# A change to a kernel

A Trainium2 kernel in Tile. Each change is traced through the code before it is run; then its result is given, and at the end why.

## The inputs

From the reference program:

~~~python
D_MODEL = 1024
BATCH = 1
SEQ = 1024
DEPTH = 1
GRID_W = 64
CTX_LEN = 256
N_MIXERS = 3
N_MOD = 6
NORM_EPS = 1e-6
FFN_HIDDEN = ((8 * D_MODEL + 3 * 256 - 1) // (3 * 256)) * 256
S5_GROUP_CH = 16
S5_GROUPS = D_MODEL // S5_GROUP_CH
S5_STATE = 64
SSD_D_INNER = 2 * D_MODEL
SSD_HEADDIM = 64
SSD_HEADS = SSD_D_INNER // SSD_HEADDIM
SSD_GROUPS = 8
SSD_HPG = SSD_HEADS // SSD_GROUPS
SSD_STATE = 128
SSD_CONV = 5
SSD_CHUNK = 128
SSD_BC_DIM = 2 * 2 * SSD_GROUPS * SSD_STATE
SSD_CONV_DIM = SSD_D_INNER + SSD_BC_DIM
SSD_IN_DIM = SSD_D_INNER + SSD_CONV_DIM + 2 * SSD_HEADS
NA_HEADS = 16
NA_HEAD_DIM = D_MODEL // NA_HEADS
NA_ROWS = 8
NA_COLS = 16
N_S5 = (DEPTH + N_MIXERS - 1) // N_MIXERS
N_SSD = (DEPTH + N_MIXERS - 2) // N_MIXERS
N_NA = (DEPTH + N_MIXERS - 3) // N_MIXERS
kernel_name = "hybrid_s5_ssd_natten_prefix_dit"
F32 = jnp.float32
~~~

The reference program's inputs, by name, type and shape:

~~~text
x: float32 [1, 1024, 1024]
c: float32 [1, 1024]
ctx: float32 [1, 256, 1024]
c_ctx: float32 [1024]
ada_w: float32 [1, 1024, 6144]
ada_b: float32 [1, 6144]
norm_mix: float32 [1, 1024]
norm_ffn: float32 [1, 1024]
norm_final: float32 [1024]
ffn_w1: float32 [1, 1024, 2816]
ffn_w3: float32 [1, 1024, 2816]
ffn_w2: float32 [1, 2816, 1024]
s5_lam_re: float32 [1, 2, 64, 64]
s5_lam_im: float32 [1, 2, 64, 64]
s5_log_step: float32 [1, 2, 64]
s5_b_re: float32 [1, 2, 64, 64, 16]
s5_b_im: float32 [1, 2, 64, 64, 16]
s5_c_re: float32 [1, 2, 64, 16, 64]
s5_c_im: float32 [1, 2, 64, 16, 64]
s5_d: float32 [1, 1024]
s5_w_glu: float32 [1, 1024, 1024]
s5_b_glu: float32 [1, 1024]
ssd_w_in: float32 [0, 1024, 8256]
ssd_conv_w: float32 [0, 5, 6144]
ssd_conv_b: float32 [0, 6144]
ssd_dt_bias: float32 [0, 2, 32]
ssd_a_log: float32 [0, 2, 32]
ssd_d: float32 [0, 32]
ssd_norm: float32 [0, 2048]
ssd_w_out: float32 [0, 2048, 1024]
na_w_qkv: float32 [0, 1024, 3072]
na_w_o: float32 [0, 1024, 1024]
na_rpb: float32 [0, 16, 15, 31]
~~~

## The kernel

This version passes the check below. Parts that the changes do not touch are left out, as marked.

~~~python
import math
from contextlib import ExitStack
import numpy as np
import concourse.bass as bass
import concourse.tile as tile
from concourse import mybir
F32 = mybir.dt.float32
R32 = mybir.dt.float32r
I32 = mybir.dt.int32
AF = mybir.ActivationFunctionType
OP = mybir.AluOpType
AX = mybir.AxisListType
P = 128
D = 1024
# ... lines 15 to 18 left out
T = 8
G = 64
HC = 16
# ... lines 22 to 30 left out
def s5_ffn_kernel(tc, a, out):
    nc = tc.nc
    V, S, E, PE, SY = nc.vector, nc.scalar, nc.gpsimd, nc.tensor, nc.sync
    ctx = ExitStack()
    with ctx:
        ctx.enter_context(tc.manual_schedule())
        sb = ctx.enter_context(tc.tile_pool(name="sb", bufs=1))
        def region(tag, kb, dt=F32):
            return sb.tile([P, int(kb * 256)], dt, tag=tag, name=tag)
        def view(reg, kb, shape, parts=P):
            off = int(round(kb * 256))
            n = int(np.prod(shape))
            v = reg[:parts, off:off + n]
            if len(shape) > 1:
                names = "abcdef"[:len(shape)]
                v = v.rearrange(f"p ({' '.join(names)}) -> p {' '.join(names)}",
                                **{k: d for k, d in zip(names, shape)})
            return v
        R0 = region("r0", 7)
        RA = region("ra", 80.5)
        RU1, RU2 = region("ru1", 25), region("ru2", 15)
        C01, C23 = region("c01", 32), region("c23", 32)
        RXa, RXc = region("rxa", 8), region("rxc", 8)
        def bc(ap, axis, n):
            sh = list(ap.shape)
            sh.insert(axis, n)
            return ap.unsqueeze(axis).to_broadcast(sh)
        def tt(o, x, y, op, eng=V):
            eng.tensor_tensor(out=o, in0=x, in1=y, op=op)
        def stt(o, x, s, y, op0, op1, eng=V):
            eng.scalar_tensor_tensor(out=o, in0=x, scalar=s, in1=y, op0=op0, op1=op1)
        def ts(o, x, s1, op0, s2=None, op1=None, eng=V):
            if op1 is None:
                eng.tensor_scalar(out=o, in0=x, scalar1=s1, scalar2=None, op0=op0)
            else:
                eng.tensor_scalar(out=o, in0=x, scalar1=s1, scalar2=s2, op0=op0, op1=op1)
        MUL, ADD, SUB = OP.mult, OP.add, OP.subtract
        pos = [0.0]
        def small(shape, parts=P):
            v = view(R0, pos[0], shape, parts)
# ... lines 71 to 83 stand in the diff
        PSTR = RA.ap[0][0]
        def slots(s0, s1, swap=False):
            return bass.AP(tensor=RA.tensor, offset=RA.offset + s0 * P + (G if swap else 0),
                           ap=[[PSTR, P], [-G if swap else G, 2], [(s1 - s0) * P + 32, 2], [1, 32]])
        UB = [view(RU1 if b < 5 else RU2, 5 * b if b < 5 else 5 * (b - 5), [8, 160]) for b in range(8)]
        def Ug(g):
            return UB[g // 8][:, g % 8]
        YA, YB = view(RU1, 0, [3, T, 256]), view(RU2, 0, [T, 256])
        def Yq(q):
            return YA[:, q] if q < 3 else YB
        CL = [view(C01, 0, [2, 16, 8, HC]), view(C01, 16, [2, 16, 8, HC]),
              view(C23, 0, [2, 16, 8, HC]), view(C23, 16, [2, 16, 8, HC])]
        psA = tc.tile_pool(name="psA", bufs=1, space=bass.MemoryType.PSUM, reuse_waits="tile")
        pA = psA.__enter__()
        def pw(shape=(4, P)):
# ... lines 99 to 128 stand in the diff
        ts(k1, lst, LOG2E, MUL, MAGIC, ADD)
        tt(k2, lre, lre, MUL)
        ts(k1, k1, MAGIC, SUB, -127.0, OP.max)
        tt(k3, lim, lim, MUL)
        ts(k1, k1, 127.0, OP.min)
        tt(k2, k2, k3, ADD)
        stt(r1, k1, -LN2H, lst, MUL, ADD)
# ... lines 136 to 166 left out
        for j in range(5, 0, -1):
            stt(sn, sn, SC[j], u2, ADD, MUL)
            stt(cs, cs, CC[j + 1], u2, ADD, MUL)
        stt(sn, sn, 1.0, r2, ADD, MUL)
        stt(cs, cs, CC[1], u2, ADD, MUL)
# ... lines 172 to 179 stand in the diff
        stt(qi, pp, 1.0, q1, ADD, MUL)
        tt(pr, pr, q2, ADD)
        tt(r1, qi, lim, MUL)
        ts(PW[:, 0, 0], pr, 1.0, ADD)
        tt(r2, pr, lre, MUL)
        tt(sn, qi, lre, MUL)
        tt(cs, pr, lim, MUL)
        tt(r1, r1, r2, ADD)
# ... lines 188 to 190 left out
        def cmul(o, x, y, m, eng, tmp):
            a_, b_ = tmp[:, 0, :m], tmp[:, 1, :m]
            yr, yi = (bc(bc(y[:, i], 1, 2), 1, m) for i in range(2))
            tt(a_, x, yr, MUL, eng)
            tt(b_, x[:, :, ::-1], yi, MUL, eng)
            tt(o[:, :, 0], a_[:, :, 0], b_[:, :, 0], SUB, eng)
            tt(o[:, :, 1], a_[:, :, 1], b_[:, :, 1], ADD, eng)
        cmul(PW[:, 1:2], PW[:, 0:1], PW[:, 0], 1, V, cva)
        cmul(CP[:, 1:2], CP[:, 0:1], PW[:, 0], 1, V, cva)
        cmul(PW[:, 3:4], PW[:, 1:2], PW[:, 1], 1, V, cva)
        cmul(CP[:, 2:4], CP[:, 0:2], PW[:, 1], 2, V, cva)
        cmul(CP[:, 4:8], CP[:, 0:4], PW[:, 3], 4, V, cva)
# ... lines 203 to 209 stand in the diff
            sl = slice(64 * d, 64 * d + 64)
# ... lines 211 to 236 stand in the diff
        def bl_mul(hb):
            b, d = divmod(hb, 2)
# ... lines 239 to 245 stand in the diff
        def bl_tr(hb):
            b, d = divmod(hb, 2)
            t1 = BLt[hb % 2][0]
            for j in range(2):
                pt = pw()
                for i in range(4):
# ... lines 252 to 306 stand in the diff
            tt(uc, ctxT[:, gs], bc(rsc, 1, 8), MUL, E)
            tt(uc, uc, bc(cols[:, 1, 1, gs], 2, 32), MUL, E)
            tt(uc, uc, bc(cols[:, 1, 0, gs], 2, 32), ADD, E)
        def u_lat(b):
            for g4 in (2 * b, 2 * b + 1):
                pt = pw()
                for i in range(4):
                    PE.transpose(pt[:, i], X[:, 4 * g4 + i].rearrange("p s h -> p (s h)"), ident)
# ... lines 315 to 321 left out
        def sums(hb):
            b, d = divmod(hb, 2)
            for j in range(4):
                w = Win[(2 * hb + j // 2) % 8]
                pp_ = pw([512])
                pv = pp_[:, 0:320].rearrange("p (r c) -> p r c", r=2)
                for ri in range(2):
                    for gp in range(2):
                        i = 2 * (j % 2) + gp
# ... lines 331 to 350 stand in the diff
        for hb in range(16):
            sums(hb)
# ... lines 353 to 543 stand in the diff
        def gt(k, half):
            pt = pe8([4, P])
            for i in range(4):
                PE.transpose(pt[:, i], Yq(k // 2)[:, 4 * half + i, (k % 2) * P:(k % 2) * P + P], ident)
            h_, l_ = GH[half]
            S.copy(h_[:, :, k], pt)
# ... lines 550 to 570 stand in the diff
        GH[1] = (view(GR, 0, [4, 8, P]), view(GR, 16, [4, 8, P]))
        WR = [(view(GR, 32 + 16 * i, [8 * 256]), view(GR, 40 + 16 * i, [8 * 256])) for i in range(2)]
        W2R = [(view(GR, 64 + 8 * i, [D]), view(GR, 68 + 8 * i, [D])) for i in range(2)]
        BGh, BGl, ones2 = view(GR, 72, [D], parts=1), view(GR, 76, [D], parts=1), view(GR, 64, [P], parts=1)
        x2 = view(C23, 0, [T, D])
        for h in range(4):
            SY.dma_start(x2[:, 2 * h:2 * h + 2], xr[:, 2 * h:2 * h + 2])
# ... lines 578 to 580 left out
        S.copy(ones2, epsc[0:1, 1:2].to_broadcast([1, P]))
        def split(raw, hl):
            S.copy(hl[0], raw)
            tt(hl[1], raw, hl[0].bitcast(F32), SUB)
        def load_glu(cq):
            SY.dma_start(wraw.rearrange("p (k n) -> p k n", k=8),
                         a["w_glu"][:, cq * 256:(cq + 1) * 256].rearrange("(k p) n -> p k n", p=P))
# ... lines 588 to 594 stand in the diff
        def gh_(s):
            h_, l_ = GH[s // 4]
            return h_[:, s % 4], l_[:, s % 4]
        sg = [view(RU2, 8 + i, [256]) for i in range(2)]
        jk = view(RU2, 10, [256])
        ui = [0]
        def glu_unit(cq, s):
            wH, wL = (w.rearrange("p (k n) -> p k n", k=8) for w in WR[cq % 2])
            cs_ = slice(cq * 256, cq * 256 + 256)
            h_, l_ = gh_(s)
# ... lines 605 to 628 left out
        def h2t(s, pool):
            def xb(k):
                return Yq(k // 2)[:, s, (k % 2) * P:(k % 2) * P + P]
            h_, l_ = gh_(s)
            for kk in range(2):
                pt = pool([4, P])
                for i in range(4):
                    PE.transpose(pt[:, i], xb(4 * kk + i), ident)
                for i in range(4):
                    k = 4 * kk + i
                    if i % 2:
                        ts(xb(k), pt[:, i], mod2[:, 1, k:k + 1], MUL, mod2[:, 0, k:k + 1], ADD)
                    else:
                        S.activation(xb(k), pt[:, i], AF.Identity, bias=mod2[:, 0, k:k + 1], scale=mod2[:, 1, k:k + 1])
            hv = YA[:, :, s].rearrange("p q (k n) -> p q k n", k=2)
            h6, l6 = (t[:, 0:6].rearrange("p (q k) n -> p q k n", k=2) for t in (h_, l_))
            S.copy(h6, hv)
            tt(l6, hv, h6.bitcast(F32), SUB)
            hv = YB[:, s].rearrange("p (k n) -> p k n", k=2)
            S.copy(h_[:, 6:8], hv)
            tt(l_[:, 6:8], hv, h_[:, 6:8].bitcast(F32), SUB)
# ... lines 650 to 652 left out
        for cq in range(4):
            if cq < 3:
                load_glu(cq + 1)
            for s in range(T):
# ... lines 657 to 662 left out
                if cq == 3 and s >= 5:
                    h2t(s - 5, pe8)
        rms_half(1)
        h2t(3, pe8)
        psE.__exit__(None, None, None)
        psF = tc.tile_pool(name="psF", bufs=1, space=bass.MemoryType.PSUM, reuse_waits="tile")
        pF = psF.__enter__()
# ... lines 670 to 701 stand in the diff
                    pd = pf([512])
                    ns = slice(512 * n, 512 * n + 512)
                    cs_ = slice(s * P, s * P + P)
                    for i, ft in enumerate(fts):
                        ghh, ghl = gr[ft % NG]
                        wH, wL = W2R[ft % 2]
# ... lines 708 to 714 left out
        NFb = view(RXa, 0, [D])
        SY.dma_start(NFb, a["norm_final"].to_broadcast([P, D]))
        junk2 = view(RXc, 0, [D])
        def fin(s):
            S.activation(junk2, x2[:, s], AF.Square, accum_out=fss[:, s:s + 1])
            S.activation(frs[:, s:s + 1], fss[:, s:s + 1], AF.Sqrt, bias=epsc[:, 0:1], scale=1.0 / D)
            V.reciprocal(frs[:, s:s + 1], frs[:, s:s + 1])
# ... lines 722 to 739 stand in the diff
            if 2 * p + 2 < NFT:
                up(2 * p + 2, 0)
                up(2 * p + 2, 1)
            down([2 * p, 2 * p + 1], p == NFT // 2 - 1)
# ... lines 744 to 748 left out
def layouts(i):
    f = {k: np.asarray(v) for k, v in i.items()}
    c = np.ascontiguousarray
    a = {}
    ident = np.eye(P, dtype=np.float32)
    blk = np.kron(np.eye(8, dtype=np.float32), np.ones((HC, HC), np.float32))
    pat = np.tile(np.eye(HC, dtype=np.float32), (8, 1))
# ... lines 756 to 785 stand in the diff
    a["w13"] = c(w.transpose(3, 2, 0, 1, 4))
    a["w2"] = c(f["ffn_w2"][0])
    a["norm_final"] = c(f["norm_final"].reshape(1, D))
    return a
# ... lines 790 to 802 left out
~~~

## The check

Each version is built for the chip and then run in the instruction-level simulator with its race detector on. The run must end, and the outputs must be finite and agree with the reference within bounds. A version can fail by a data race, a semaphore race, a deadlock, NaN or inf, wrong values, a read of memory that it has not written, or a refusal by the build. The simulator fills memory that was never written with NaN and refuses most reads of bytes that still belong to an earlier tile. Tile gives a tile its slot at its first write; tiles of one tag take their slots in the order in which the code first writes them, while other ready work may be reordered; a deadlock over slots is found when the kernel is built. The race detector takes semaphore waits and drains, with what follows from them, as order. Queue order serves between TensorE's matmuls and transposes, except in the row-tile case below; on another engine it does not order a compute instruction's write after an earlier compute instruction's read, whatever the distance. It also counts as data races, when nothing orders them, two engines on one PSUM bank and 32-partition quadrant, reads included; two matmuls from different row tiles of one tiling mode into one bank and quadrant; and two Pool instructions in which different Q7 cores both read or both write the same 16 partitions, the cores being counted from each operand's start partition. A wait on an engine's compute instruction covers its earlier compute instructions. Most reads of SBUF or PSUM bytes last written under another tensor's name are refused, padding included.

## Change 1, to the kernel above

~~~diff
--- before.py
+++ after.py
@@ -71,13 +71,20 @@
             pos[0] += int(np.prod(shape)) / 256
             assert pos[0] <= 7, pos[0]
             return v
-        ident, blk, pat, sgn = small([P]), small([P]), small([HC]), small([4])
+        cpk = small([2 * P + P + HC + 4 + T + 16 + 16])
+        ident, blk, sel = (cpk[:, i * P:(i + 1) * P] for i in range(3))
+        o_ = 3 * P
+        pat, sgn, msk = cpk[:, o_:o_ + HC], cpk[:, o_ + HC:o_ + HC + 4], cpk[:, o_ + HC + 4:o_ + HC + 12]
+        sc2 = cpk[:, o_ + HC + 12:o_ + HC + 28].rearrange("p (k r) -> p k r", r=2)
+        dcol = cpk[:, o_ + HC + 28:o_ + HC + 44]
+        modb = small([6, T])
+        nrm = small([2, T])
         cols = small([2, 2, G])
-        LL, LI = small([2, 2, G]), small([2, G])
-        st2 = small([2, G])
+        LS = small([2, 3, G])
         KD = small([4, 4, HC])
-        sc2, scs, dcol = small([8, 2]), small([8, 2]), small([16])
-        ss, rstd, rsc, mod2, epsc = small([T]), small([T]), small([32]), small([2, 8]), small([2])
+        scs = small([8, 2])
+        ss, rstd, rsc, mod2, epsc = small([T]), small([T]), small([32]), small([2, T]), small([2])
+        mcol = small([4, T])
         ssq, ss2, rt = small([T, 4]), small([T]), small([T])
         fss, frs = small([T]), small([T])
         ST = view(RA, 0, [161, 2, 2, 32])
@@ -99,30 +106,32 @@
             return pA.tile([P] + list(shape), F32, tag="w", name="pw", bufs=4)
         lamp = view(RU2, 0, [3, P])
         SY.dma_start(lamp, a["lam"])
-        S.dma_start(sc2, a["c2"])
-        cpk = R0[:, 0:P + P + HC + 4]
         S.dma_start(cpk, a["cpk"])
-        S.dma_start(dcol, a["dcol"])
-        GN = view(RXc, 0, [3, HC], parts=64)
-        S.dma_start(GN, a["gn"])
-        BXY = view(C01, 0, [2, P, HC])
-        for d in range(2):
-            SY.dma_start(BXY[:, :, d * 64:(d + 1) * 64], a["bxy"][:, :, d * 64:(d + 1) * 64])
+        S.dma_start(modb, a["modb"])
+        S.dma_start(nrm, a["nrm"])
+        BXY = view(C01, 0, [2, 2, 2, 32, HC])
+        for h in range(2):
+            SY.dma_start(BXY[:, h], a["bxy"][:, h])
         X = view(RA, 0, [G, T, HC])
         xr = a["x"].rearrange("(c s) d -> c s d", s=T)
         for h in range(4):
             SY.dma_start(X[:, 16 * h:16 * h + 16], a["xg"][:, 16 * h:16 * h + 16])
-        ctxT = view(RA, 32, [G, 32])
-        SY.dma_start(ctxT, a["ctxT"])
         stage = [view(RA, 48 + 8 * i, [2048]) for i in range(4)]
         adaw = a["ada_w"]
         for k in range(4):
             SY.dma_start(stage[k], adaw[k * P:(k + 1) * P, 0:2048])
+        ctxT = view(RA, 32, [G, 32])
+        SY.dma_start(ctxT, a["ctxT"])
         def t_(i):
             return view(RU2, 1.5 + 0.5 * i, [P])
         V.memset(epsc[:, 0:1], EPS)
         V.memset(epsc[:, 1:2], 1.0)
         S.activation(scs, sc2, AF.Silu)
+        junk = view(RA, 40, [2048])
+        for s in range(T):
+            S.activation(junk[:, :D].rearrange("p (g h) -> p g h", h=HC), X[:, :, s], AF.Square,
+                         accum_out=ss[:, s:s + 1])
+        S.activation(rstd, ss, AF.Sqrt, bias=epsc[:, 0:1], scale=1.0 / D)
         lre, lim, lst = lamp[:, 0], lamp[:, 1], lamp[:, 2]
         dt, al, be, k1, k2, k3, r1, p1, r2, u2, sn, cs, q1, q2, pw2, kp, rp, pp, pw3 = [t_(i) for i in range(19)]
         E7 = [1 / 5040, 1 / 720, 1 / 120, 1 / 24, 1 / 6, 0.5, 1.0]
@@ -172,8 +181,13 @@
         stt(q2, sn, -2.0, sn, MUL, MUL)
         stt(q1, cs, 1.0, sn, ADD, MUL)
         ts(q1, q1, 2.0, MUL)
-        PW = view(RU1, 0, [9, 2, P])
-        CP = view(RU1, 9, [T, 2, P])
+        PW = view(RU1, 0, [12, 2, P])
+        CP = view(RU1, 12, [T, 2, P])
+        LTa = pA.tile([P, 512], F32, tag="r0", name="lta")
+        LTb = pA.tile([P, 512], F32, tag="r1", name="ltb")
+        st1, st2 = (t[:, 384:512].rearrange("p (r d g) -> p r d g", r=2, d=2) for t in (LTa, LTb))
+        LQ = [t.rearrange("p (r e) -> p r e", e=G) for t in (LTa[:, 0:192], LTa[:, 192:384], LTb[:, 0:192], LTb[:, 192:384])]
+        LQ.append(LS[:, 1])
         cva, cvb = view(C23, 0, [2, 4, 2, P]), view(C23, 16, [2, 4, 2, P])
         pr, qi = u2, PW[:, 0, 1]
         stt(pr, q2, 1.0, pp, ADD, MUL)
@@ -203,7 +217,8 @@
         cmul(PW[:, 2:3], PW[:, 1:2], PW[:, 0], 1, E, cvb)
         cmul(PW[:, 4:7], PW[:, 0:3], PW[:, 3], 3, E, cvb)
         cmul(PW[:, 7:8], PW[:, 3:4], PW[:, 3], 1, E, cvb)
-        cmul(PW[:, 8:9], PW[:, 7:8], PW[:, 7], 1, E, cvb)
+        for p in range(7, 11):
+            cmul(PW[:, p + 1:p + 2], PW[:, p:p + 1], PW[:, p], 1, E, cvb)
         LB = view(C23, 8, [2, T, P])
         LC = view(RXa, 0, [2, T, P])
         for d in range(2):
@@ -211,26 +226,20 @@
             cp_ = CP[:, ::-1, :, sl] if d == 0 else CP[:, :, :, sl]
             S.copy(LB[:, 0, :, sl], cp_[:, :, 0])
             ts(LB[:, 1, :, sl], cp_[:, :, 1], sgn[:, 0:1], MUL)
-        junk = view(RA, 40, [2048])
-        for s in range(T):
-            S.activation(junk[:, :D].rearrange("p (g h) -> p g h", h=HC), X[:, :, s], AF.Square,
-                         accum_out=ss[:, s:s + 1])
-        sqc = junk.rearrange("p (g c) -> p g c", c=32)
-        S.activation(sqc, ctxT, AF.Square)
-        S.activation(rstd, ss, AF.Sqrt, bias=epsc[:, 0:1], scale=1.0 / D)
-        pss = pw([512])
-        for i in range(4):
-            PE.matmul(pss, blk, junk[:, i * 512:(i + 1) * 512], start=i == 0, stop=i == 3)
         for d in range(2):
             sl = slice(64 * d, 64 * d + 64)
             pc = PW[:, 0:8, :, sl] if d == 0 else PW[:, 7::-1, :, sl]
             S.activation(LC[:, 0, :, sl], pc[:, :, 0], AF.Copy, scale=sgn[:, 1:2])
             S.activation(LC[:, 1, :, sl], pc[:, :, 1], AF.Copy, scale=-1.0)
-        for gp in range(2):
-            pv = PW[64 * gp:64 * gp + 64, 7:9].rearrange("p k r (d g) -> p (k r) d g", d=2)
-            S.copy(LL[64 * gp:64 * gp + 64].rearrange("p k r (d g) -> p (k r) d g", d=2), pv[:, :, :, gp::2])
-        S.activation(LI[:, 0], LL[:, 0, 1], AF.Copy, scale=-1.0)
-        S.copy(LI[:, 1], LL[:, 0, 1])
+        for p in range(5):
+            for gp in range(2):
+                o = LQ[p][64 * gp:64 * gp + 64]
+                v = PW[64 * gp:64 * gp + 64, 7 + p].rearrange("p r (d g) -> p r d g", d=2)[:, :, :, gp::2]
+                S.copy(o[:, 0::2].rearrange("p r (d g) -> p r d g", d=2), v)
+                S.activation(o[:, 1].rearrange("p (d g) -> p d g", d=2), v[:, 1], AF.Copy, scale=-1.0)
+        S.copy(LS[:, 0], LQ[0])
+        sqc = junk.rearrange("p (g c) -> p g c", c=32)
+        S.activation(sqc, ctxT, AF.Square)
         BLt = [(view(C01, 16 + 8 * i, [8, T, HC]), view(C01, 20 + 8 * i, [8, T, HC])) for i in range(2)]
         Win = [view(C23, 2 * i, [4, P]) for i in range(4)] + [view(C23, 16 + 2 * i, [4, P]) for i in range(4)]
         BB = view(C23, 24, [2, G, HC])
@@ -239,7 +248,7 @@
             es = slice(64 * d + 8 * b, 64 * d + 8 * b + 8)
             for i in range(2):
                 l_ = bc(LB[:, i, :, es].rearrange("p s g -> p g s"), 3, HC)
-                tt(BLt[hb % 2][i], bc(BXY[:, i, es], 2, T), l_, MUL)
+                tt(BLt[hb % 2][i], bc(BXY[:, b // 4, i, d, 8 * (b % 4):8 * (b % 4) + 8], 2, T), l_, MUL)
         def bl_add(hb):
             t1, t2 = BLt[hb % 2]
             tt(t1, t1, t2, ADD, E)
@@ -252,55 +261,43 @@
                     PE.transpose(pt[:, i], t1[:, 4 * j + i].rearrange("p s h -> p (s h)"), ident)
                 S.copy(Win[(2 * hb + j) % 8], pt)
             S.copy(BB[:, d, 8 * b:8 * b + 8], t1[:, :, 7 if d == 0 else 0])
-        rows = [pA.tile([P, 512], F32, tag=f"r{i}", name="row") for i in range(4)]
+        pc = pA.tile([P, 2, T, 2], F32, tag="r3", name="pc")
+        PE.matmul(pc, ident, bc(modb[:, 0:2], 3, 2), start=True, stop=False)
         def ada1(k):
             st = stage[k % 4]
             if k >= 4:
                 SY.dma_start(st, adaw[k * P:(k + 1) * P, 0:2048])
-            for i in range(4):
-                PE.matmul(rows[i][:2], scs[:, k], st[:, i * 512:(i + 1) * 512], start=k == 0, stop=k == 7)
+            for j in range(16):
+                PE.matmul(pc[:, j // 8, j % 8], st[:, j * P:(j + 1) * P], scs[:, k], start=False, stop=k == 7 and j == 15)
         def bl_make(hb):
             if hb < 16:
                 bl_mul(hb)
                 bl_add(hb)
-        bl_make(0)
-        bl_make(1)
         V.reciprocal(rstd, rstd)
         for s in range(T):
             ts(X[:, :, s], X[:, :, s], rstd[:, s:s + 1], MUL)
-        V.tensor_reduce(rsc, pss.rearrange("p (g c) -> p c g", c=32), AX.X, ADD)
-        S.activation(rsc, rsc, AF.Sqrt, bias=epsc[:, 0:1], scale=1.0 / D)
-        V.reciprocal(rsc, rsc)
+        bl_make(0)
+        bl_make(1)
         for hb in range(4):
             ada1(2 * hb)
             ada1(2 * hb + 1)
             bl_tr(hb)
             bl_make(hb + 2)
-        RW = view(RU1, 17, [G, 2, HC], parts=2)
-        GM = view(RXc, 0.25, [2, 2, HC], parts=64)
-        GD = view(RXc, 1, [4, T, HC], parts=64)
+        pss = pw([512])
         for i in range(4):
-            g0 = 32 * (i % 2)
-            o = RW[:, g0:g0 + 32, i // 2]
-            r_ = rows[i][:2].rearrange("r (g h) -> r g h", h=HC)
-            if i % 2:
-                V.tensor_copy(o, r_)
-            else:
-                S.copy(o, r_)
-        for r in range(2):
-            SY.dma_start(GM[:, r].rearrange("g b h -> g (b h)"), RW[r:r + 1].rearrange("o g b h -> o g (b h)"))
-        tt(GM, GM, bc(GN[:, 0:2], 1, 2), ADD)
-        stt(GM[:, :, 1], GM[:, :, 1], 1.0, bc(GN[:, 2], 1, 2), ADD, MUL)
-        V.tensor_copy(GD, bc(GM.rearrange("p a b h -> p (a b) h"), 2, T))
-        pcol = pw([4, G])
-        for i in range(4):
-            PE.transpose(pcol[:, i], GD[:, i].rearrange("p s h -> p (s h)"), ident[:64, :64])
-        V.tensor_copy(cols.rearrange("p r b g -> p (r b) g"), pcol)
+            PE.matmul(pss, blk, junk[:, i * 512:(i + 1) * 512], start=i == 0, stop=i == 3)
+        V.tensor_reduce(rsc, pss.rearrange("p (g c) -> p c g", c=32), AX.X, ADD)
+        S.activation(rsc, rsc, AF.Sqrt, bias=epsc[:, 0:1], scale=1.0 / D)
+        V.reciprocal(rsc, rsc)
+        cb = view(RXc, 0, [2, 2, T])
+        mx = view(RXc, 1, [2, 2, G])
+        V.tensor_copy(cb[:, :, 0], pc[:, 0].rearrange("p j r -> p r j"))
+        stt(cb[:, :, 1], pc[:, 1].rearrange("p j r -> p r j"), 1.0, bc(nrm[:, 0], 1, 2), ADD, MUL)
+        tt(mx.rearrange("p r b (j g) -> p (r b j) g", g=T), bc(cb.rearrange("p r b j -> p (r b j)"), 2, T), bc(msk, 1, 32), MUL)
+        pcol = pw([2, 2, G])
+        PE.matmul(pcol, sel, mx, start=True, stop=True)
+        V.tensor_copy(cols, pcol)
         stt(KD.rearrange("p q g h -> p (q g) h"), bc(pat, 1, 16), 1.0, bc(dcol, 2, HC), MUL, MUL)
-        LT = pA.tile([P, 3, 2, G], F32, tag="r3", name="LT")
-        S.copy(LT[:, 0], bc(LL[:, 1, 0], 1, 2))
-        S.activation(LT[:, 1, 0], LL[:, 1, 1], AF.Copy, scale=-1.0)
-        S.copy(LT[:, 1, 1], LL[:, 1, 1])
         def u_ctx(b):
             uc = UB[b][:, :, 0:32]
             gs = slice(8 * b, 8 * b + 8)
@@ -331,20 +328,33 @@
                         PE.matmul(pv[64 * gp:64 * gp + 64, ri], w[:, i, 64 * ri:64 * ri + 64],
                                   Ug(8 * b + 2 * j + gp), start=True, stop=True)
                 S.copy(ST[:, 0:160, :, d, 4 * b + j].rearrange("p j r -> p r j"), pv)
-        def rot(dst, src, e0, eng, tmps):
+        def rot(dst, src, lq, e0, eng, tmps, out=None):
             n, ne = dst.shape[1], dst.shape[3]
             ta, tb = (t[:, :2 * n * ne].rearrange("p (s r e) -> p s r e", r=2, e=ne) for t in tmps)
-            tt(ta, src, bc(bc(LL[:, 0, 0, e0:e0 + ne], 1, 2), 1, n), MUL, eng)
-            tt(tb, src[:, :, ::-1], bc(LI[:, :, e0:e0 + ne], 1, n), MUL, eng)
+            tt(ta, src, bc(bc(lq[:, 0, e0:e0 + ne], 1, 2), 1, n), MUL, eng)
+            tt(tb, src[:, :, ::-1], bc(lq[:, 1:3, e0:e0 + ne], 1, n), MUL, eng)
             tt(dst, dst, ta, ADD, eng)
-            tt(dst, dst, tb, ADD, eng)
-        ptmp = {E: [view(RXc, 3 + 2.5 * i, [640]) for i in range(2)],
-                V: [view(C01, 16 + 2.5 * i, [640]) for i in range(2)]}
+            tt(out if out is not None else dst, dst, tb, ADD, eng)
+        ptmp = {V: [view(RXc, i, [256]) for i in range(2)], E: [view(RXc, 2 + i, [256]) for i in range(2)]}
+        ttmp = [[view(C01, 8 * h + 2 * i, [512]) for i in range(2)] for h in range(2)]
         def pair(hb, eng):
             b, d = divmod(hb, 2)
-            ev, od = ST[:, 0:160:2, :, d, 4 * b:4 * b + 4], ST[:, 1:160:2, :, d, 4 * b:4 * b + 4]
-            src, dst = (ev, od) if d == 0 else (od, ev)
-            rot(dst, src, 32 * d + 4 * b, eng, ptmp[eng])
+            gs = slice(4 * b, 4 * b + 4)
+            o, i = (33, 32) if d == 0 else (96, 97)
+            rot(ST[:, o:o + 63:2, :, d, gs], ST[:, i:i + 63:2, :, d, gs],
+                LQ[0] if eng is V else LS[:, 0], 32 * d + 4 * b, eng, ptmp[eng])
+        def ctx_tree(h):
+            gs = slice(16 * h, 16 * h + 16)
+            for p in range(5):
+                w = 2 << p
+                for d in range(2):
+                    o, i = (w - 1, w // 2 - 1) if d == 0 else (0, w // 2)
+                    rot(ST[:, o:32:w, :, d, gs], ST[:, i:32:w, :, d, gs], LQ[p], 32 * d + 16 * h, V, ttmp[h],
+                        ST[:, 160:161, :, 1, gs] if p == 4 and d == 1 else None)
+        Cs = [view(RXc, 4, [2, 2, 16, HC]), view(RXc, 0, [2, 2, 16, HC])]
+        def cs_load(q):
+            S.dma_start(Cs[q % 2], a["cxy"][:, :, :, 16 * q:16 * q + 16])
+        cs_load(0)
         for b in range(8):
             u_ctx(b)
             u_lat(b)
@@ -353,191 +363,191 @@
             if hb < 12:
                 bl_tr(hb + 4)
                 bl_make(hb + 6)
-            if 1 <= hb < 15:
-                pair(hb - 1, E)
-        pair(14, V)
-        pair(15, E)
-        Cs = view(RXc, 0, [2, 2, 16, HC])
-        ct = view(RXc, 4, [8, T, HC])
-        KX = view(RA, 8, [4, 15, HC])
-        KQ = view(RA, 0, [16, P])
-        BB3 = view(RA, 12, [2, 16, HC])
-        kf = [pA.tile([P, 4, 112], F32, tag=f"r{d}", name="kf") for d in range(2)]
-        k0 = pA.tile([P, 4, HC], F32, tag="r2", name="k0")
-        for z in (kf[0], kf[1], k0):
-            V.memset(z, 0.0)
-        def cl_gen(q, eng):
-            SY.dma_start(Cs, a["cxy"][:, :, :, 16 * q:16 * q + 16])
+            if hb >= 1:
+                pair(hb - 1, E if hb % 2 else V)
+            if hb == 9:
+                ctx_tree(0)
+        pair(15, V)
+        cs_load(1)
+        ctx_tree(1)
+        KQ = view(RA, 0, [8, P])
+        KX = view(RA, 4, [4, 15, HC])
+        BB3 = view(RA, 7.75, [2, 16, HC])
+        Csg = view(RA, 9.75, [2, 16, HC])
+        ctE = view(RA, 11.75, [4, T, HC])
+        kt = pA.tile([P, 2, 240], F32, tag="r2", name="kt")
+        V.memset(kt, 0.0)
+        def cl_gen(q, eng, ct):
+            n = ct.shape[1]
             for d in range(2):
-                for hf in range(2):
-                    es = slice(64 * d + 16 * q + 8 * hf, 64 * d + 16 * q + 8 * hf + 8)
-                    o = CL[q][:, d, 8 * hf:8 * hf + 8]
-                    def l_(i):
-                        return bc(LC[:, i, :, es].rearrange("p s g -> p g s"), 3, HC)
+                for g0 in range(0, 16, n):
+                    es = slice(64 * d + 16 * q + g0, 64 * d + 16 * q + g0 + n)
+                    o = CL[q][:, d, g0:g0 + n]
                     for i, dst in enumerate((o, ct)):
-                        cs_ = Cs[:, i, d, 8 * hf:8 * hf + 8]
-                        tt(dst, bc(cs_, 2, T), l_(i), MUL, eng)
+                        tt(dst, bc(Cs[q % 2][:, i, d, g0:g0 + n], 2, T),
+                           bc(LC[:, i, :, es].rearrange("p s g -> p g s"), 3, HC), MUL, eng)
                     tt(o, o, ct, ADD, eng)
-            S.activation(Cs[:, 0], Cs[:, 0], AF.Copy, scale=sgn[:, 1:2])
         def bb(q, d, gl):
             return BB[:, d, 16 * q + gl] if q < 3 else BB3[:, d, gl]
-        def k_zero(q):
-            for gq in range(4):
-                for gi in range(4):
-                    gl = gi * 4 + gq
+        def k_mats(q):
+            S.activation(Csg, Cs[q % 2][:, 0], AF.Copy, scale=sgn[:, 1:2])
+            for hq in range(2):
+                for g_ in range(2):
+                    for gi in range(4):
+                        gq = 2 * hq + g_
+                        gl = gi * 4 + gq
+                        kv = kt[32 * gi:32 * gi + HC, g_]
+                        tp = (0, 32 * gi)
+                        PE.matmul(kv[:, 112:128], ident[:, 32 * gi:32 * gi + HC], KD[:, q, gq], start=True, stop=False, tile_position=tp)
+                        for d in range(2):
+                            PE.matmul(kv[:, 112:128], bb(q, d, gl), Csg[:, d, gl], start=False, stop=d == 1, tile_position=tp)
+                        PE.matmul(kv[:, 0:112], bb(q, 1, gl), CL[q][:, 1, gl, 1:8], start=True, stop=True, tile_position=tp)
+                        PE.matmul(kv[:, 128:240], bb(q, 0, gl), CL[q][:, 0, gl, 0:7], start=True, stop=True, tile_position=tp)
+                S.copy(KX[:, 2 * hq:2 * hq + 2].rearrange("p g t h -> p g (t h)"), kt)
+        def windows(h8):
+            for s in range(T):
+                for g2 in range(2):
+                    gi = 2 * h8 + g2
+                    SY.dma_start(
+                        KQ[s * HC:(s + 1) * HC, 4 * g2:4 * g2 + 4],
+                        KX[32 * gi:32 * gi + 16, :, 7 - s:15 - s].rearrange("p g t h -> p g (t h)"))
+        def intra(q, h8):
+            pis = []
+            for g4 in range(2):
+                pi = pw([4, T, HC])
+                for i in range(4):
+                    PE.matmul(pi[:, i].rearrange("p t h -> p (t h)"), Ug(16 * q + 8 * h8 + 4 * g4 + i)[:, 32:160],
+                              KQ[:, 4 * g4 + i], start=True, stop=True)
+                pis.append(pi)
+            return pis
+        def step(lq, in0, in1, o0, o1):
+            l_ = lq.rearrange("p r (d g) -> p r d g", d=2)
+            tt(st1, slots(in0, in1), bc(l_[:, 0], 1, 2), MUL)
+            tt(st2, slots(in0, in1, True), l_[:, 1:3], MUL)
+            tt(slots(o0, o1), st1, slots(o0, o1), ADD)
+            tt(slots(o0, o1), st2, slots(o0, o1), ADD)
+        MB = view(RXa, 0, [2, D])
+        pm = pA.tile([P, 4, T], F32, tag="r3", name="pm")
+        PE.matmul(pm, ident, modb[:, 2:6], start=True, stop=False)
+        stg = [view(C23, 16 + 2 * i, [512]) for i in range(4)]
+        ada_list = [(b, h, k) for b in range(4) for h in range(2) for k in range(8)]
+        ada_at = [0, 0]
+        def ada_load(n):
+            for i in range(ada_at[0], min(ada_at[0] + n, 64)):
+                b, h, k = ada_list[i]
+                c0 = (2 + b) * D + 512 * h
+                SY.dma_start(stg[i % 4], adaw[k * P:(k + 1) * P, c0:c0 + 512])
+            ada_at[0] = min(ada_at[0] + n, 64)
+        def ada(n):
+            for i in range(ada_at[1], min(ada_at[1] + n, 64)):
+                if ada_at[0] <= i:
+                    ada_load(1)
+                b, h, k = ada_list[i]
+                for j in range(4):
+                    PE.matmul(pm[:, b, 4 * h + j:4 * h + j + 1], stg[i % 4][:, j * P:(j + 1) * P], scs[:, k, 0:1],
+                              start=False, stop=i == 63 and j == 3)
+            ada_at[1] = min(ada_at[1] + n, 64)
+        def mod_cols():
+            S.copy(mcol, pm)
+            S.copy(mod2[:, 0], mcol[:, 1])
+            tt(mod2[:, 1], mcol[:, 2], epsc[:, 1:2].to_broadcast([P, T]), ADD, E)
+            tt(mod2[:, 1], mod2[:, 1], nrm[:, 1], MUL, E)
+            for i, b in enumerate((0, 3)):
+                for h in range(2):
+                    pb = pw()
+                    for j in range(4):
+                        PE.matmul(pb[:, j], mcol[:, b, 4 * h + j:4 * h + j + 1].to_broadcast([P, P]), ident, start=True, stop=True)
+                    S.copy(MB[:, i, 512 * h:512 * h + 512].rearrange("p (j n) -> p j n", j=4), pb)
+        ftmp = [view(RXa, 2 * i, [512]) for i in range(2)]
+        def fill(q, d):
+            gs = slice(8 * q, 8 * q + 8)
+            o, i = (32, 31) if d == 0 else (97, 98)
+            rot(ST[:, o:o + 63:2, :, d, gs], ST[:, i:i + 63:2, :, d, gs], LS[:, 0], 32 * d + 8 * q, E, ftmp)
+        HSr = [view(RXc, 4 * i, [8, P]) for i in range(2)]
+        eacc = [view(RU2, 8 + 2 * i, [4, T, HC]) for i in range(2)]
+        def restack(q, h8, late, eng):
+            g0 = 8 * q + 4 * h8
+            for d in range(2):
+                c0 = 64 * (d ^ late)
+                t0 = (31 if d == 0 else 33) + c0
+                for gp in range(2):
+                    for ri in range(2):
+                        src = ST[64 * gp:64 * gp + 64, t0:t0 + 64, ri, d, g0:g0 + 4].rearrange("p j g -> p g j")
+                        dst = HSr[h8][64 * ri:64 * ri + 64, gp:8:2, c0:c0 + 64]
+                        if eng[d] is S:
+                            S.copy(dst, src)
+                        else:
+                            eng[d].tensor_copy(dst, src)
+        def outputs(q, h8, late, pool):
+            pos_ = []
+            for g4 in range(2):
+                po = pool([4, T, HC])
+                pos_.append(po)
+                for i in range(4):
+                    gl = 4 * g4 + i
                     for d in range(2):
-                        PE.matmul(k0[32 * gi:32 * gi + HC, gq], bb(q, d, gl), Cs[:, 0, d, gl],
-                                  start=d == 0, stop=d == 1, tile_position=(0, 32 * gi))
-        def k_zero_evac(q):
-            tt(KD[:, q], k0, KD[:, q], ADD)
-        def k_rest(q):
-            for gq in range(4):
-                for gi in range(4):
-                    gl = gi * 4 + gq
-                    for d in range(2):
-                        PE.matmul(kf[d][32 * gi:32 * gi + HC, gq], bb(q, d, gl),
-                                  CL[q][:, d, gl, 0:7] if d == 0 else CL[q][:, d, gl, 1:8],
-                                  start=True, stop=True, tile_position=(0, 32 * gi))
-            S.copy(KX[:, :, 8:15].rearrange("p g t h -> p g (t h)"), kf[0])
-            S.copy(KX[:, :, 0:7].rearrange("p g t h -> p g (t h)"), kf[1])
-            S.copy(KX[:, :, 7], KD[:, q])
-            for s in range(T):
-                for gi in range(4):
-                    SY.dma_start(
-                        KQ[s * HC:(s + 1) * HC, 4 * gi:4 * gi + 4],
-                        KX[32 * gi:32 * gi + 16, :, 7 - s:15 - s].rearrange("p g t h -> p g (t h)"))
-        def intra(q):
-            pis = []
-            for g4 in range(4):
-                pi = pw([4, T, HC])
-                pis.append(pi)
-                for i in range(4):
-                    PE.matmul(pi[:, i].rearrange("p t h -> p (t h)"), Ug(16 * q + 4 * g4 + i)[:, 32:160],
-                              KQ[:, 4 * g4 + i], start=True, stop=True)
-            for g4, pi in enumerate(pis):
-                S.copy(Yq(q)[:, :, 64 * g4:64 * g4 + 64].rearrange("p t (g h) -> p g t h", g=4), pi)
+                        c0 = 64 * (d ^ late)
+                        PE.matmul(po[c0:c0 + 64, i].rearrange("p t h -> p (t h)"), HSr[h8][:, gl, c0:c0 + 64],
+                                  CL[q][:, d, 8 * h8 + gl].rearrange("p t h -> p (t h)"), start=True, stop=True)
+            return pos_
+        def yview(q, h8, g4):
+            c0 = 128 * h8 + 64 * g4
+            return Yq(q)[:, :, c0:c0 + 64].rearrange("p t (g h) -> p g t h", g=4)
+        def early(q, h8):
+            restack(q, h8, 0, (S, S))
+            for g4, po in enumerate(outputs(q, h8, 0, pw)):
+                S.copy(eacc[g4], po)
+                y = yview(q, h8, g4)
+                tt(y, y, eacc[g4], ADD, E)
+        def k_and_intra(q):
+            k_mats(q)
+            windows(0)
+            ada(4)
+            pis = intra(q, 0)
+            windows(1)
+            ada(4)
+            pis += intra(q, 1)
+            for i, pi in enumerate(pis):
+                S.copy(yview(q, i // 2, i % 2), pi)
+        ct0 = view(C23, 4, [8, T, HC])
+        ct1 = view(C23, 0, [8, T, HC])
+        S.copy(BB3, BB[:, :, 48:64])
+        cl_gen(0, E, ct0)
+        cl_gen(1, V, ct1)
+        for k in range(32):
+            step(LQ[1], 31 + 2 * k, 160 - 2 * k, 33 + 2 * k, 158 - 2 * k)
+        ada(12)
+        k_and_intra(0)
+        cs_load(2)
+        cl_gen(2, E, ctE)
+        k_and_intra(1)
+        cs_load(3)
+        ada(12)
+        k_and_intra(2)
+        ada(64)
+        cl_gen(3, E, ctE)
         for q in range(2):
-            cl_gen(q, V)
-            k_zero(q)
-            k_zero_evac(q)
-        def step(in0, in1, o0, o1, s0, s1):
-            tt(LT[:, 2].rearrange("p r (d g) -> p r d g", d=2), slots(in0, in1), LT[:, 0].rearrange("p r (d g) -> p r d g", d=2), MUL)
-            tt(st2.rearrange("p r (d g) -> p r d g", d=2), slots(in0, in1, True), LT[:, 1].rearrange("p r (d g) -> p r d g", d=2), MUL)
-            tt(LT[:, 2], LT[:, 2], st2, ADD)
-            tt(slots(o0, o1), LT[:, 2].rearrange("p r (d g) -> p r d g", d=2), slots(s0, s1), ADD)
-        for k in range(1, 16):
-            o1 = 30 - 2 * k
-            step(2 * k - 1, o1 + 2, 2 * k + 1, o1 if k < 15 else 160, 2 * k + 1, o1)
-        S.copy(BB3, BB[:, :, 48:64])
-        cl_gen(2, E)
-        MB = view(RXa, 0, [2, D])
-        stg = [view(RXc, 4 * i, [2, 512]) for i in range(2)]
-        M16 = view(RA, 14, [P], parts=16)
-        N16 = view(RA, 14.5, [2, P], parts=16)
-        unit = [0]
-        def ada_unit(b, hf):
-            c0 = (2 + b) * D + 512 * hf
-            m = 1 if b in (1, 2) else P
-            pm = pw([512])[:m]
-            for k2_ in range(5):
-                st = stg[unit[0] % 2]
-                unit[0] += 1
-                if k2_ < 4:
-                    SY.dma_start(st, adaw[256 * k2_:256 * k2_ + 256, c0:c0 + 512].rearrange("(k p) n -> p k n", p=P))
-                    for k in range(2):
-                        lt = scs[:, 2 * k2_ + k, 0:1]
-                        PE.matmul(pm, lt if m == 1 else lt.to_broadcast([P, P]), st[:, k],
-                                  start=k2_ == 0 and k == 0, stop=False)
-                else:
-                    SY.dma_start(st[0:1, 0], a["ada_b"][:, c0:c0 + 512])
-                    PE.matmul(pm, epsc[0:1, 1:2].to_broadcast([1, m]), st[0:1, 0], start=False, stop=True)
-            if m == 1:
-                mt = MB[0:1, 1, 512 * hf:512 * hf + 512]
-                S.copy(mt, pm)
-                r0 = (b - 1) * 8 + 4 * hf
-                SY.dma_start(M16[r0:r0 + 4], mt.rearrange("o (k f) -> o k f", f=P))
-            else:
-                S.copy(MB[:, 0 if b == 0 else 1, 512 * hf:512 * hf + 512], pm)
-        def mod_cols():
-            tt(M16, M16, N16[:, 1], ADD)
-            tt(M16, M16, N16[:, 0], MUL)
-            pm2 = pw([16])
-            PE.transpose(pm2, M16, ident[:16, :16])
-            S.copy(mod2.rearrange("p b k -> p (b k)"), pm2)
-        k_rest(0)
-        intra(0)
-        k_rest(1)
-        intra(1)
-        k_zero(2)
-        SY.dma_start(N16, a["n16"])
-        ftmp = {E: [view(RU2, 8 + 2 * i, [512]) for i in range(2)],
-                V: [view(RA, 2 * i, [512]) for i in range(2)]}
-        def fill(q, d, lo, hi, eng):
-            b0, b1 = (32, 31) if d == 0 else (33, 34)
-            gs = slice(8 * q, 8 * q + 8)
-            dst = ST[:, b0 + 2 * lo:b0 + 2 * hi - 1:2, :, d, gs]
-            src = ST[:, b1 + 2 * lo:b1 + 2 * hi - 1:2, :, d, gs]
-            rot(dst, src, 32 * d + 8 * q, eng, ftmp[eng])
-        for k in range(63):
-            step(31 + 2 * k, 160 - 2 * k, 33 + 2 * k, 158 - 2 * k, 33 + 2 * k, 158 - 2 * k)
-            if k == 20:
-                k_zero_evac(2)
-                k_rest(2)
-                cl_gen(3, E)
-                intra(2)
-                k_zero(3)
-            if k == 34:
-                k_zero_evac(3)
-                k_rest(3)
-                intra(3)
-                for q in range(4):
-                    for d in range(2):
-                        fill(q, d, 32 * d, 32 * d + 32, E)
-                for b in (1, 2):
-                    for hf in range(2):
-                        ada_unit(b, hf)
-            if k == 56:
-                mod_cols()
-                for b in (0, 3):
-                    for hf in range(2):
-                        ada_unit(b, hf)
+            for d in range(2):
+                fill(q, d)
+        k_and_intra(3)
+        for q in range(4):
+            if q >= 2:
+                for d in range(2):
+                    fill(q, d)
+            for h8 in range(2):
+                early(q, h8)
+        mod_cols()
+        for k in range(64, 127):
+            step(LQ[0], 31 + k, 160 - k, 32 + k, 159 - k)
         psA.__exit__(None, None, None)
         psE = tc.tile_pool(name="psE", bufs=1, space=bass.MemoryType.PSUM, reuse_waits="tile")
         pE = psE.__enter__()
         def pe8(shape, tag="e", bufs=8):
             return pE.tile([P] + list(shape), F32, tag=tag, name="pe", bufs=bufs)
-        HSr = [view(RA, 0, [2, 8, P]), view(RXc, 0, [2, 8, P])]
-        def restack(q, h8):
-            hs = HSr[h8]
-            for d in range(2):
-                for gp in range(2):
-                    for ri in range(2):
-                        g0 = 8 * q + 4 * h8
-                        t0 = 31 if d == 0 else 33
-                        src = ST[64 * gp:64 * gp + 64, t0:t0 + 128, ri, d, g0:g0 + 4].rearrange("p j g -> p g j")
-                        dst = hs[64 * ri:64 * ri + 64, d, gp:8:2]
-                        if d == 0:
-                            S.copy(dst, src)
-                        else:
-                            V.tensor_copy(dst, src)
-        def outputs(q, h8):
-            pos_ = []
-            for g4 in range(2):
-                po = pe8([4, T, HC])
-                pos_.append(po)
-                for i in range(4):
-                    gl = 4 * g4 + i
-                    for d in range(2):
-                        PE.matmul(po[:, i].rearrange("p t h -> p (t h)"), HSr[h8][:, d, gl],
-                                  CL[q][:, d, 8 * h8 + gl].rearrange("p t h -> p (t h)"),
-                                  start=d == 0, stop=d == 1)
-            return pos_
         def add_gelu(q, h8, pos_):
             for g4 in range(2):
-                c0 = 128 * h8 + 64 * g4
-                yv = Yq(q)[:, :, c0:c0 + 64]
-                y4 = yv.rearrange("p t (g h) -> p g t h", g=4)
-                tt(y4, pos_[g4], y4, ADD)
+                y = yview(q, h8, g4)
+                tt(y, pos_[g4], y, ADD)
             yv = Yq(q)[:, :, 128 * h8:128 * h8 + 128]
             S.activation(yv, yv, AF.Gelu_apprx_tanh)
         GH = [None, None]
@@ -550,21 +560,20 @@
             tt(l_[:, :, k], pt, h_[:, :, k].bitcast(F32), SUB)
         pend = None
         for q in range(4):
-            fill(q, 0, 32, 64, V)
-            fill(q, 1, 0, 32, E)
             for h8 in range(2):
-                restack(q, h8)
-                po = outputs(q, h8)
+                restack(q, h8, 1, (S, V))
+                po = outputs(q, h8, 1, pe8)
                 if pend:
                     add_gelu(*pend)
                 pend = (q, h8, po)
             if q == 1:
                 G0 = region("c01", 32, R32)
                 GH[0] = (view(G0, 0, [4, 8, P]), view(G0, 16, [4, 8, P]))
-            if q >= 2:
-                for k in range(3 if q == 2 else 0):
+            if q == 2:
+                for k in range(3):
                     gt(k, 0)
-                for k in range(3, 5) if q == 3 else ():
+            if q == 3:
+                for k in range(3, 6):
                     gt(k, 0)
         add_gelu(*pend)
         GR = region("ra", 80.5, R32)
@@ -588,7 +597,7 @@
             split(wraw, WR[cq % 2])
         load_glu(0)
         split(BGr, (BGh, BGl))
-        for k in range(5, 8):
+        for k in range(6, 8):
             gt(k, 0)
         for k in range(8):
             gt(k, 1)
@@ -670,32 +679,35 @@
         def pf(shape):
             return pF.tile([P] + list(shape), F32, tag="dn", name="pd", bufs=4)
         NG = 3
-        GRi = region("ru1", 25, R32)
-        gr = [(view(GRi, 8 * i, [D]), view(GRi, 8 * i + 4, [D])) for i in range(NG)]
+        gr = []
         w2raw = view(RU2, 0, [D])
         tmp = [view(RU2, 4 + 2 * i, [512]) for i in range(2)]
         def load2(ft):
             SY.dma_start(w2raw, a["w2"][ft * P:(ft + 1) * P])
             tt(w2raw, w2raw, MB[:, 1], MUL)
             split(w2raw, W2R[ft % 2])
-        def up(ft, n):
+        def up_mm(ft, n, b):
             wH, wL = (w.rearrange("p (w k n) -> p w k n", w=2, k=8) for w in WR[ft % 2])
-            ghh, ghl = gr[ft % NG]
             h_, l_ = GH[n]
             ps_ = []
             for w in range(2):
-                pu = pF.tile([P, 512], F32, tag=f"u{w}{n}", name="pu")
+                pu = pF.tile([P, 512], F32, tag=f"u{w}{b}", name="pu")
                 ps_.append(pu)
                 for k in range(8):
                     PE.matmul(pu, wH[:, w, k], h_[:, :, k], start=k == 0, stop=False)
                     PE.matmul(pu, wH[:, w, k], l_[:, :, k], start=False, stop=False)
                     PE.matmul(pu, wL[:, w, k], h_[:, :, k], start=False, stop=k == 7)
+            return ps_
+        def up_act(ft, n, ps_):
+            ghh, ghl = gr[ft % NG]
             t = tmp[n]
             S.activation(t, ps_[0], AF.Silu)
             tt(t, ps_[1], t, MUL)
             ns = slice(512 * n, 512 * n + 512)
             S.copy(ghh[:, ns], t)
             tt(ghl[:, ns], t, ghh[:, ns].bitcast(F32), SUB)
+        def up(ft, n):
+            up_act(ft, n, up_mm(ft, n, n))
         def down(fts, last):
             for s in range(T):
                 for n in range(2):
@@ -722,18 +734,25 @@
             stt(x2[:, s], x2[:, s], frs[:, s:s + 1], NFb, MUL, MUL)
             SY.dma_start(out.rearrange("(c s) d -> c s d", s=T)[:, s], x2[:, s])
         load13(1)
-        for s in range(4, 8):
-            if s == 4:
-                up0 = up
+        first = [up_mm(0, 0, 0)]
+        for s in range(4, 6):
             h2t(s, pf)
-        up(0, 0)
+        first.append(up_mm(1, 0, 1))
+        for s in range(6, 8):
+            h2t(s, pf)
+        GRi = region("ru1", 25, R32)
+        for i in range(NG):
+            gr.append((view(GRi, 8 * i, [D]), view(GRi, 8 * i + 4, [D])))
+        for ft in range(2):
+            up_act(ft, 0, first[ft])
         up(0, 1)
         load2(0)
         load2(1)
         for p in range(NFT // 2):
             if 2 * p + 2 < NFT:
                 load13(2 * p + 2)
-            up(2 * p + 1, 0)
+            if p > 0:
+                up(2 * p + 1, 0)
             up(2 * p + 1, 1)
             if 2 * p + 3 < NFT:
                 load13(2 * p + 3)
@@ -756,30 +775,26 @@
     sg = np.zeros((P, 4), np.float32)
     sg[:64, 0], sg[64:, 0] = -1, 1
     sg[:64, 1], sg[64:, 1] = 1, -1
-    a["cpk"] = c(np.concatenate([ident, blk, pat, sg], 1))
+    sel = np.tile(np.eye(HC, dtype=np.float32), (8, 8))
+    msk = np.kron(np.eye(8, dtype=np.float32), np.ones((HC, 1), np.float32))
+    cc = np.stack([f["c"].reshape(8, P), f["c_ctx"].reshape(8, P)]).transpose(2, 1, 0).reshape(P, 16)
+    dd = f["s5_d"].reshape(4, 4, 4, HC)
+    dd = np.broadcast_to(dd.transpose(1, 3, 0, 2)[:, None], (4, 2, HC, 4, 4)).reshape(P, 16)
+    a["cpk"] = c(np.concatenate([ident, blk, sel, pat, sg, msk, cc, dd], 1))
+    a["modb"] = c(f["ada_b"].reshape(6, 8, P).transpose(2, 0, 1))
+    a["nrm"] = c(np.stack([f["norm_mix"].reshape(8, P), f["norm_ffn"].reshape(8, P)]).transpose(2, 0, 1))
     tr = lambda t: np.tile(t[0].reshape(P, NS).T, (2, 1))
     ls = np.broadcast_to(f["s5_log_step"][0].reshape(1, P), (P, P))
     a["lam"] = c(np.stack([tr(f["s5_lam_re"]), tr(f["s5_lam_im"]), ls], 1))
-    a["c2"] = c(np.stack([f["c"].reshape(8, P), f["c_ctx"].reshape(8, P)]).transpose(2, 1, 0))
-    dd = f["s5_d"].reshape(4, 4, 4, HC)
-    dd = np.broadcast_to(dd.transpose(1, 3, 0, 2)[:, None], (4, 2, HC, 4, 4))
-    a["dcol"] = c(dd.reshape(P, 16))
     br, bi = (f[n][0].reshape(P, NS, HC).transpose(1, 0, 2) for n in ("s5_b_re", "s5_b_im"))
-    a["bxy"] = c(np.stack([np.concatenate([br, bi]), np.concatenate([bi, br])], 1))
+    bxy = np.stack([np.concatenate([br, bi]), np.concatenate([bi, br])], 1).reshape(P, 2, 2, 2, 32, HC)
+    a["bxy"] = c(bxy.transpose(0, 3, 1, 2, 4, 5))
     cr, ci = (f[n][0].transpose(3, 0, 1, 2) for n in ("s5_c_re", "s5_c_im"))
     a["cxy"] = c(np.stack([np.concatenate([cr, ci]), np.concatenate([ci, cr])], 1))
     a["x"] = c(f["x"][0])
     a["xg"] = c(f["x"].reshape(P, T, G, HC).transpose(0, 2, 1, 3))
     a["ctxT"] = c(f["ctx"].reshape(32, T, G, HC).transpose(1, 3, 2, 0).reshape(P, G, 32))
     a["ada_w"] = c(f["ada_w"][0])
-    a["ada_b"] = c(f["ada_b"])
-    ab = f["ada_b"].reshape(6, G, HC)
-    a["gn"] = c(np.stack([ab[0], ab[1], f["norm_mix"].reshape(G, HC)], 1))
-    n16 = np.zeros((16, 2, P), np.float32)
-    n16[:8, 0] = 1
-    n16[8:, 0] = f["norm_ffn"].reshape(8, P)
-    n16[8:, 1] = 1
-    a["n16"] = n16
     a["w_glu"] = c(f["s5_w_glu"][0])
     a["b_glu"] = c(f["s5_b_glu"])
     w = np.stack([f["ffn_w1"][0], f["ffn_w3"][0]]).reshape(2, 8, P, NFT, P)
~~~

### Trace

1. The diff in order.
 - R0 repacked: `cpk` grows to 444 columns (sel, msk, sc2, dcol folded in); modb, nrm, LS and mcol are new; LL, LI and st2 go.
 - Loads: bxy is split by group half; ctxT goes after the ada stages; the row statistics move up.
 - PW becomes [12,2,P] and CP moves to RU1+12 KiB. LTa and LTb take PSUM tags r0 and r1 and hold `LQ[0]` to `LQ[3]` and st1/st2. PW is squared up to index 11.
 - BXY index; `pc` (r3) replaces four row banks; `cols` comes from a `sel` matmul.
 - `rot` takes lq and out; pair covers half the chain; `ctx_tree`; Cs double-buffered; `kt` (r2).
 - KQ halved; ada via `pm` (r3); fill, early/late outputs, HSr in RXc, eacc in RU2.
 - gt schedule; up split into `up_mm`/`up_act`, GRi created later; host layouts.

2. R0 space in floats: 444+48+16+256+384+256+16+8+8+32+16+2+32+32+8+8+8+8 = 1582 of 1792. The host concatenates ident, blk, sel, pat, sg, msk, cc, dd, and the offsets 384, 400, 404, 412, 428 match the slices. It fits.

3. PSUM: `w` has 4 buffers and r0 to r3 one bank each, 8 in all. kt is 2·240 = 480 floats and LTa is 512, each within a bank. pm takes pc's slot; pc's last readers are the `tensor_copy` and `stt` into cb, long before. Are banks over-held? intra takes 2+2 `pw` tiles, and `ada` between them uses pm only, so exactly four are live.

4. Does `pc` accumulate properly? `PE.matmul(pc, ident, bc(modb[:, 0:2], 3, 2), start=True, stop=False)` sets the bits on all 32 columns; later column pairs use start=False. The Trainium skill's PSUM page says a starting matmul clears the bits of its whole bank and quadrants. Nothing else starts in r3 during the group, as bl_tr writes `w` banks. pm works likewise: 64 units, and `ada_at` caps at 64, so the later `ada(4)` calls in k_and_intra(3) are empty.

5. cols: cb[r,b,j] times msk gives mx at group 8j+g only where p//16 == g. `sel` sums k%16 == m%16, so cols[m,r,b,8j+g] is channel 128j+16g+m%16. This is right for both r, with c first in `cc`.

6. kt: each quadrant starts at columns 112:128 with KD, adds d=0 and d=1, and only then starts 0:112 and 128:240. A clear of bits after a group's last add leaves its data. Partitions 16..31 of each quadrant are never written by PE; does `S.copy(KX..., kt)` read NaN? `V.memset(kt, 0.0)` covers them. The row position is 0 throughout, so no second row tile enters a bank.

7. LQ: rows 0 and 2 get (re, im), row 1 gets -im. rot uses lq[:,0] and lq[:,1:3] with swapped src, giving the right signs. PW[7+p] = λ^(8·2^p). Could Pool touch PSUM? pair passes `LQ[0] if eng is V else LS[:, 0]`, and fill passes LS[:,0]. ctx_tree and step run on V. In step each op has one PSUM input: slots×l_, then st1+slots. The PSUM limit of one VectorE tensor input is kept.

8. ctx_tree: p=0, d=0: o=1, i=0, step 2, 16 slots, tmp 2·16·16 = 512 floats, the size of ttmp. p=4: slot 31 += slot 15. d=1: slot 0 with 16, result to slot 160. ttmp lies over BXY; at hb=9 `bl_make(15)`, the last BXY read, has already been issued, and the overlap is tracked. Half 0 needs b 0..3, that is hb up to 7.

9. Chain: pair d=0 handles 33..95 from 32..94; d=1 handles 96..158 from 97..159. step with LQ[1], k=0: 31→33, 160→158; k=31: 93→95, 98→96. fill writes 32..94 and 97..159. Singles k=64: 95→96, 96→95 on the separate d columns; k=126: 157→158, 34→33. Late restack reads d=0 95..158 and d=1 33..96; early reads 31..94 and 97..160. Every read slot is finished.

10. RA over ST: KQ 0..4, KX to 7.75, BB3 to 9.75, Csg to 11.75, ctE to 13.75 KiB; slot 31 starts at 15.5 KiB. The context slots below it are dead after `ctx_tree(1)`. This holds.

11. Other overlays. CL[3] covers BB and stg at C23 16..32: cl_gen(3) follows k_and_intra(2) and `ada(64)`, and bb(3) uses BB3. CL[2] covers ct0, ct1 and LB after their use. Cs[0] is reloaded after k_and_intra(0), Cs[1] after k_and_intra(1), whose Csg read is done. ftmp overlays LC after cl_gen(3), the last LC reader; MB is written after fill. HSr overlays Cs after k_mats(3). eacc sits on UB6/UB7 after intra(3). Yq(0..3) are written only after the intra that reads the U groups beneath.

12. Outputs: early writes po[0:64] with d=0 and po[64:128] with d=1, each its own matmul and quadrants. S copies all 128 partitions to eacc and Pool adds it in SBUF. Late swaps the halves and V adds. Each half receives both directions exactly once. Pool operands all start at partition 0, so cores keep their own partitions.

13. mod_cols: mcol = pm; mod2[1] = (scale+1)·norm_ffn; the broadcast matmul gives out[m,n] = mcol[n]. Blocks 0 and 3 go to MB. These equal the old N16 path.

14. gt(5,0) at q=3 reads Yq(2) columns 128..255; add_gelu(2,1) is issued at q=3, h8=0, before it. GH[0] reuses c01 after outputs(1,1), CL[1]'s last reader.

15. FFN: up_mm(0,0,0) holds u00/u10 and up_mm(1,0,1) holds u01/u11, while h2t uses four `dn`: 8 banks. Could up(0,1) deadlock on u01? up_act(1,0) is written before it and releases that bank. GRi first appears after h2t(7), so YA's bytes are free when gr is written. up(1,0) is skipped only for p=0. load13(0) stands in lines left out; its call does not move in the diff.

16. bxy: reshape (i,d,h,g), transpose to (h,i,d,g); BXY[:, b//4, i, d, 8*(b%4)...] selects entry 64d+8b. This agrees.

17. No fault was found. The riskiest new access is Pool and VectorE sharing λ powers placed in PSUM, closed by `LQ[0] if eng is V else LS[:, 0]`; next is the scratch over dead context slots, closed by the 13.75 KiB end against slot 31 at 15.5 KiB. The forecast is a pass, with residual doubt in overlay tracking and left-out lines.

Verdict before the run: it passes the check (chance of passing: 80 in 100).

### Result

The version passed the check.

## Why change 1 passed

A near version deadlocked:

~~~text
DeadlockException: Deadlock detected!
Tile ru1_4490 (needed by I-4547, InstTensorCopy from kernel.py::705) is waiting for a slot of tag 'ru1' (without tag= or offset=, a tile's tag is its name) of pool 'sb' (bufs=1); all of that tag's slots are held by ru1_62.
Tile pd_4647 (needed by I-4648, InstMatmult from kernel.py::644) is waiting for a slot of tag 'dn' of pool 'psF' (bufs=4); all of that tag's slots are held by pd_4549, pd_4558, pd_4571, pd_4580.
If the tiles on a line above must be live at the same time, raise bufs= for their tag or give some of them another tag.
  line 805, in kernel: with tile.TileContext(nc) as tc:
~~~

From that version to this one (the hunks that bear on the fault; 5 others are left out):

~~~diff
--- before.py
+++ after.py
@@ -679,6 +680,5 @@
             return pF.tile([P] + list(shape), F32, tag="dn", name="pd", bufs=4)
         NG = 3
-        GRi = region("ru1", 25, R32)
-        gr = [(view(GRi, 8 * i, [D]), view(GRi, 8 * i + 4, [D])) for i in range(NG)]
+        gr = []
         w2raw = view(RU2, 0, [D])
         tmp = [view(RU2, 4 + 2 * i, [512]) for i in range(2)]
@@ -687,11 +687,10 @@
             tt(w2raw, w2raw, MB[:, 1], MUL)
             split(w2raw, W2R[ft % 2])
-        def up(ft, n):
+        def up_mm(ft, n, b):
             wH, wL = (w.rearrange("p (w k n) -> p w k n", w=2, k=8) for w in WR[ft % 2])
-            ghh, ghl = gr[ft % NG]
             h_, l_ = GH[n]
             ps_ = []
             for w in range(2):
-                pu = pF.tile([P, 512], F32, tag=f"u{w}{n}", name="pu")
+                pu = pF.tile([P, 512], F32, tag=f"u{w}{b}", name="pu")
                 ps_.append(pu)
                 for k in range(8):
@@ -699,4 +698,7 @@
                     PE.matmul(pu, wH[:, w, k], l_[:, :, k], start=False, stop=False)
                     PE.matmul(pu, wL[:, w, k], h_[:, :, k], start=False, stop=k == 7)
+            return ps_
+        def up_act(ft, n, ps_):
+            ghh, ghl = gr[ft % NG]
             t = tmp[n]
             S.activation(t, ps_[0], AF.Silu)
@@ -705,4 +707,6 @@
             S.copy(ghh[:, ns], t)
             tt(ghl[:, ns], t, ghh[:, ns].bitcast(F32), SUB)
+        def up(ft, n):
+            up_act(ft, n, up_mm(ft, n, n))
         def down(fts, last):
             for s in range(T):
@@ -731,10 +735,15 @@
             SY.dma_start(out.rearrange("(c s) d -> c s d", s=T)[:, s], x2[:, s])
         load13(1)
-        up(0, 0)
+        first = [up_mm(0, 0, 0)]
         for s in range(4, 6):
             h2t(s, pf)
-        up(1, 0)
+        first.append(up_mm(1, 0, 1))
         for s in range(6, 8):
             h2t(s, pf)
+        GRi = region("ru1", 25, R32)
+        for i in range(NG):
+            gr.append((view(GRi, 8 * i, [D]), view(GRi, 8 * i + 4, [D])))
+        for ft in range(2):
+            up_act(ft, 0, first[ft])
         up(0, 1)
         load2(0)
~~~

The place most likely to break is the first write to the new `ru1` tile. That tag has one slot (`bufs=1`). The old `ru1` tile holds Yq(0) to Yq(2), which `h2t` reads and rewrites for s = 4 to 7.

The near version coded `up(0, 0)` ahead of those calls. Its `S.copy(ghh[:, ns], t)` writes `gr`, a view of the new `ru1`. That agrees with the message's InstTensorCopy I-4547 waiting on ru1_62.

The later `h2t` evacuations, `S.activation(xb(k), ...)`, are coded behind that copy on ScalarE. So, since the kernel runs under `tc.manual_schedule()`, where each engine issues in the order written, the four `dn` tiles of h2t(4) and h2t(5) stay held, and pd_4647, likely the first transpose of h2t(6), gets none. ru1_62 cannot be released until h2t(7) is done. The cycle closes.

This version runs only `up_mm` early. It writes only PSUM tags u00, u10, u01 and u11, beside four `dn` banks, 8 in all. `GRi = region("ru1", 25, R32)` and `up_act` follow h2t(7). The kernel before the change ran all `h2t` calls before `up(0, 0)`.

The deciding rule is that a slot is taken at first write and tag slots are limited, which comes from the message and the check's text, together with each engine issuing in the order written, which comes from the kernel's `tc.manual_schedule()`.

On a chip. No chip run of this version is shown, and a pass in the simulator leaves that open.

The trace in hindsight. Step 15 decided it: "GRi first appears after h2t(7), so YA's bytes are free when gr is written" is the order the near version lacked. The recounts agree: 1582 of 1792 floats, 8 banks, 13.75 against 15.5 KiB, 64 ada units.

Step 15 omits `tmp`. `tmp[0]` lies at RU2 4 to 6 KiB, over YB rows s = 4 and 5, so an early `up_act` would also have overwritten data that h2t still reads (not run; the deadlock came first). Placing `up_act` last closes both.

Step 17 ranks the λ powers in PSUM as riskiest, though the near failure lay at `ru1`. Step 15 leaves load13(0) to left-out lines; the pass settles that doubt for the simulator.

To carry over. When, under `tc.manual_schedule()`, matmul work is hoisted ahead of the last readers of a single-slot tag, check that no write to the tag's new tile, or to scratch overlapping the old data, is hoisted with it, and that the engine doing that write does not still have to drain the old readers behind it.
